# A change to a kernel

A Trainium2 kernel in raw Bass. Each change is traced through the code before it is run; then its result is given, and at the end why.

## The inputs

From the reference program:

~~~python
D_MODEL = 1024
BATCH = 1
SEQ = 1024
DEPTH = 1
N_MEM = 256
D_MIX = D_MODEL
D_A = D_MIX // 4
D_B = D_MIX // 4
D_C = D_MIX // 2
H_A = 4
H_B = 4
H_C = 4
DH_A = D_A // H_A
DH_B = D_B // H_B
DH_C = D_C // H_C
CHUNK = 128
CONV_B = 31
CONV_C = 4
CONV_F = 3
N_XHEADS = 4
DH_X = D_MODEL // N_XHEADS
D_FF = ((8 * D_MODEL // 3 + 255) // 256) * 256
D_IN = 2 * D_A + 2 * D_B + 2 * D_C + 2 * H_C
RMS_EPS = 1e-6
LN_EPS = 1e-5
CHUNK_2 = 64
D_MIX_2 = D_MODEL
SWA_HEAD_DIM = 64
SWA_HEADS = (D_MIX_2 // 2) // SWA_HEAD_DIM
SWA_KV_HEADS = 2
SWA_WIDTH = SWA_HEADS * SWA_HEAD_DIM
SWA_KV_WIDTH = SWA_KV_HEADS * SWA_HEAD_DIM
WINDOW = 128
WINDOW_CHUNKS = WINDOW // CHUNK_2
HGRN_HEAD_DIM = 128
HGRN_WIDTH = D_MIX_2 - SWA_WIDTH
HGRN_HEADS = HGRN_WIDTH // HGRN_HEAD_DIM
IN_SIZES = (SWA_WIDTH, SWA_KV_WIDTH, SWA_KV_WIDTH,
            HGRN_WIDTH, HGRN_WIDTH, HGRN_WIDTH, HGRN_WIDTH)
D_IN_2 = sum(IN_SIZES)
IN_SPLITS = [int(v) for v in np.cumsum(IN_SIZES)[:-1]]
def setup_inputs(seed=0):
    out = dict(first_inputs(seed))
    for name, value in second_inputs(seed + 1).items():
        if name != "x":
            out[name + "_2"] = value
    return out
def setup_inputs(seed=0):
    import zlib
    import numpy as np
    out = dict(_drawn_inputs(seed))
    spreads = {}
    factors = {'b_igate': 42.587,
     'ln_a_g': 8.0,
     'ln_a_b': 8.0,
     'conv_b_b': 2.668,
     'gn_b_g': 5.74,
     'gn_b_b': 4.96,
     'conv_c_b': 2.8,
     'hn_c_g': 5.831,
     'skip_c': 8.0,
     'norm_x_g': 8.0,
     'norm_mem_g': 8.0,
     'norm_ffn_g': 3.353,
     'conv_f_b': 4.245,
     'sinks_2': 64.0,
     'hgrn_lb_2': 6.256}
    for name, (base, spread) in spreads.items():
        noise = np.random.default_rng([zlib.crc32(name.encode()), seed]).standard_normal(out[name].shape)
        drawn = base * np.exp(spread * noise) if base else spread * noise
        out[name] = __import__('jax').numpy.asarray(drawn.astype(out[name].dtype))
    for name, factor in factors.items():
        out[name] = (out[name] * factor).astype(out[name].dtype)
    return out
~~~

## The kernel

This version passes the check below. Parts that the changes do not touch are left out, as marked.

~~~python
from contextlib import ExitStack
import numpy as np
import concourse.bass as bass
from concourse import mybir
F32 = mybir.dt.float32
F32R = mybir.dt.float32r
U32 = mybir.dt.uint32
ACT = mybir.ActivationFunctionType
ALU = mybir.AluOpType
AX = mybir.AxisListType.X
P = 128
T = 1024
D = 1024
KT = D // P
HALF = 512
CH = 128
NCH = T // CH
MEM = 256
# ... lines 19 to 25 left out
BLOCKED = FC - 1
ROUNDS = 2
ROUND = BLOCKED // ROUNDS
STEPS = 7
# ... lines 30 to 36 stand in the diff
          ("z2", 38, 38), ("out2", 16, 16), ("q2", 16, 16), ("xo2", 16, 16), ("ffn2a", 4, 4),
          ("ffn2", 6 * FC, FF_EVACUATED)]
BLOCK0, PROD0 = {}, {}
# ... lines 40 to 46 left out
for _n in range(22):
# ... lines 48 to 68 left out
AGAIN = 28
# ... lines 70 to 75 left out
for _name, _n in COLS:
# ... lines 77 to 83 left out
for _name, _n in CONSTS:
# ... lines 85 to 101 left out
AT_FFN = {"ffn1": 0, "ffn2": 1}
class Seven:
    def __init__(self, name):
        n = AT_FFN[name]
# ... lines 106 to 115 stand in the diff
        return self.first_quarters + 16 * BLOCKED + u + 1
    def last_quarters(self, n):
        return self.first_quarters + 24 * BLOCKED + n
# ... lines 119 to 121 left out
        return self.first_evacuated + 8 * BLOCKED + 4 + n
    def last_added(self, n):
# ... lines 124 to 129 stand in the diff
        return c * 6 + (self.first_copied - 6 + n)
    def summed(self, c, n):
        return c * 8 + (self.first_summed - 8 + n)
    def down_summed(self, n):
        return self.first_summed + 8 * BLOCKED + n
    def loaded(self, c, unit):
        return c * 32 + 16 * (self.first_loaded - 2 + unit + 1)
    def hidden(self, c, n):
        return c * 2 + (self.first_gate + n)
    def stored(self, c, j):
        return c * 32 + 16 * (self.first_stored + j + 1)
# ... lines 141 to 156 stand in the diff
def x_loaded(k, n):
    return 16 * n + 16 * TILES_OF[k] * ROUNDS * max(0, n - 2)
# ... lines 159 to 170 left out
def program(nc, ap):
    ctx = ExitStack()
    with ctx:
        semaphores = {}
        def s(name):
            if name not in semaphores:
                semaphores[name] = ctx.enter_context(nc.semaphore(name))
            return semaphores[name]
# ... lines 179 to 333 left out
        down_hi, down_lo = ring_hi, ring_lo
# ... lines 335 to 339 left out
        lower = lambda v, k: v[:, k, 0:HALF]
# ... lines 341 to 362 left out
        by_o = lambda v: v.rearrange("p (a o i) -> p a o i", a=2, o=2)
# ... lines 364 to 371 left out
        down_source = lambda name, s_, i: (a11(i), a12(i), spare_w(name, i), a21(i), a11(i), a12(i), a22(i))[s_]
        factor_source = lambda name, s_, i: (b11(i), b21(i), spare_x(name, i), b11(i), b12(i), b22(i), b21(i))[s_]
        down_slot = lambda u: (u + 2) % 4
        factor_hi = [act_hi[:, n, 0:HALF] for n in range(4)]
        factor_lo = [act_lo[:, n, 0:HALF] for n in range(4)]
        block = ctx.enter_context(nc.Block())
        @block.sync
        def _(sp):
            def load(b, slot):
                sp.dma_start(w_raw[:, slot, :], ap["wstream"][b]).then_inc(s(f"weights_loaded{slot}"), 16)
            def loads(first, end, shift=0):
                with sp.Fori(first, end, 2) as b:
                    for j in range(2):
                        sp.wait_ge(s("weights_split"), b + j - 1)
# ... lines 386 to 388 left out
            def reordered(first, end):
                for b in range(first, end):
                    sp.wait_ge(s("weights_split"), b - 1)
                    load(stream_block(b), b % 2)
            def parts(name):
                of, again, n0 = Seven(name), AGAIN if name == "ffn2" else 0, AT_FFN[name]
                def fetch(n, at):
                    c = slice(HALF * (n % 2), HALF * (n % 2) + HALF)
                    sp.dma_start(part[n], ap["wstream"][at][:, c]).then_inc(s(f"part_loaded{n}"), 16)
                def store_hidden(c, j):
                    sp.wait_ge(s("ff_hidden"), of.hidden(c, j + 1))
                    sp.dma_start(parked_hidden[c * 2 + j], W[:, 16 + j, :]).then_inc(s("hidden_stored"), 16)
# ... lines 401 to 419 stand in the diff
                    k, _n = tile_loaded(n0, "first", i, r)
# ... lines 421 to 427 stand in the diff
                    to = hidden_second[i] if second else hidden_first[i]
                    sp.dma_start(to, halves(parked_hidden[2 * (ROUND * r + i) + second])).then_inc(s(f"x_in{k}"), 16)
                sp.wait_ge(s("weights_split"), of.b0 - 1)
                fetch(0, of.b0 - again)
                fetch(1, of.b0 - again)
                sp.wait_ge(s("weights_split"), of.b0)
# ... lines 434 to 441 left out
                sp.wait_ge(s("hidden_stored"), of.stored(ROUND - 1, 1))
                for product, first, second in ((2, (0, 1), ()), (3, (2, 3), ()), (4, (4,), (0, 1))):
                    sp.wait_ge(s("product_quarters"), of.quarters(FC - 1, 8 + product))
# ... lines 445 to 449 left out
                sp.wait_ge(s("product_quarters"), of.quarters(FC - 1, 8 + 6))
# ... lines 451 to 453 left out
                sp.wait_ge(s("product_quarters"), of.quarters(FC - 1, 16))
                for i in range(1, ROUND):
                    down_tiles_lower(i, 0)
                sp.wait_ge(s("hidden_stored"), of.stored(BLOCKED - 1, 1))
                for r in range(1, ROUNDS):
                    u0 = STEP_UNITS * (r - 1)
                    for i in range(ROUND):
# ... lines 461 to 472 stand in the diff
                for n in range(4):
                    fetch(n, of.b0 - again + 6 * BLOCKED + n // 2)
                sp.sem_inc(s("weights_loaded0"), 48 * BLOCKED + 16)
                sp.sem_inc(s("weights_loaded1"), 48 * BLOCKED + 16)
                sp.wait_ge(s("product_quarters"), of.unit(UNITS - 1))
# ... lines 478 to 482 left out
            sp.dma_start(m2_hi[:, :, :].bitcast(F32), parked_m2[:, 0:KT, :]).then_inc(s("mem_in"), 16)
            sp.dma_start(m2_lo[:, :, :].bitcast(F32), parked_m2[:, KT:2 * KT, :]).then_inc(s("mem_in"), 16)
            reordered(z0, z0 + 2)
            sp.wait_ge(s("product_quarters"), 4 * z0)
            sp.dma_start(const("swa_rest", 640), ap["consts"][:, CST["swa_rest"]:CST["swa_rest"] + 640]).then_inc(s("mem_in"), 16)
            reordered(z0 + 2, f2)
            parts("ffn2")
            for k in range(KT):
                sp.dma_start(W[:, 8 + k, :], ap["parked"][:, k, :]).then_inc(s(f"x_in{k}"), 16)
            for half in range(2):
                c = half_of(half)
                for k in range(KT):
                    n = KT // 2 * half + k // 2
                    if k % 2:
                        sp.wait_ge(*h_made("pf", n + 1))
                    else:
                        sp.wait_ge(s("parts_copied"), Seven("ffn2").copied(FC, n + 1))
                    sp.dma_start(ap["out"][:, k, c], W[:, k, c]).then_inc(s("stored"), 16)
        @block.gpsimd
        def _(pool):
# ... lines 503 to 505 left out
            def split(b, turn, slot, low_only=False, used=None):
                if low_only:
                    pool.wait_ge(s("kv_high"), low_only(b) + 1)
                else:
                    pool.wait_ge(s(f"weights_loaded{slot}"), 16 * (turn + 1))
                    if not isinstance(b, int) or b >= 2:
                        pool.wait_ge(s("product_quarters"), 4 * (b - 1 if used is None else used + 1))
                    pool.tensor_tensor(w_hi[:, slot, :], w_raw[:, slot, :], zeros, ALU.add)\
                        .then_inc(s("weights_high"), 1)
                    pool.wait_ge(s("weights_high"), b + (1 - made_elsewhere[0]))
                pool.tensor_tensor(w_lo[:, slot, :], w_raw[:, slot, :], w_hi[:, slot, :].bitcast(F32),
                                   ALU.subtract).then_inc(s("weights_split"), 1)
            made_elsewhere = [0]
            def relay(first, end, count0):
                pool.wait_ge(s("weights_split"), first)
# ... lines 521 to 555 left out
            def parts(name):
                of = Seven(name)
                def low(c, n):
                    pool.wait_ge(s("parts_high"), of.high(c, n))
                    slot = RING[(n - 1) % 7]
                    pool.tensor_tensor(ring_lo[slot], part_source[(n - 1) % 7], ring_hi[slot].bitcast(F32), ALU.subtract)\
                        .then_inc(s("parts_split"), 1)
                def chunk(c, first=False):
                    for pair in range(2):
# ... lines 565 to 567 left out
                        pool.tensor_tensor(part[2], part[0], part[2], ALU.subtract).then_inc(s("parts_summed"), 1)
                        low(c, n + 2)
                        if first and not pair:
                            pool.wait_ge(s("product_quarters"), of.first_quarters)
# ... lines 572 to 578 stand in the diff
                        pool.tensor_tensor(part[1], part_sum[:, :], part[1], ALU.subtract).then_inc(s("parts_summed"), 1)
                        low(c, n + 4)
                        low(c, n + 5)
                        low(c, n + 6)
# ... lines 583 to 606 stand in the diff
                    source, slot = part[u - UNITS] if u >= UNITS else down_source(name, *unit_of(u)[1:]), down_slot(u)
                    pool.wait_ge(s("parts_high"), of.down_high(u))
                    low_, high_ = (down_lo[slot], down_hi[slot]) if u >= UNITS else (by_o(down_lo[slot]), by_o(down_hi[slot]))
                    pool.tensor_tensor(low_, source, high_.bitcast(F32), ALU.subtract).then_inc(s("parts_split"), 1)
# ... lines 611 to 621 stand in the diff
            def split_between(b, high, low, free):
                pool.wait_ge(s(f"weights_loaded{b % 2}"), 16 * (b // 2 + 1))
                pool.wait_ge(*free)
                pool.tensor_tensor(high, w_raw[:, b % 2, :], zeros, ALU.add).then_inc(s("weights_high"), 1)
                pool.wait_ge(s("weights_high"), b + (1 - made_elsewhere[0]))
                pool.tensor_tensor(low, w_raw[:, b % 2, :], high.bitcast(F32), ALU.subtract).then_inc(s("weights_split"), 1)
# ... lines 628 to 650 left out
        def _(pe):
# ... lines 652 to 744 left out
            def half_tile(b, out, half, ready=None, free=None, beside=None, each=None, done=("product_quarters", 4)):
# ... lines 746 to 970 left out
                third_tile(3).then_inc(s("product_quarters"), 4)
# ... lines 972 to 1033 left out
                        half_tile(b + j, ff_slots[j][:, half_of(half)], half, half_operand("ffn2", half) if j == 0 else None,
                                  (s("evacuated"), PROD0["xo2"] + 15 + half) if j == 0 else None, beside,
                                  (lambda k: square_of(k - 1) if k else None) if (half, j) == (1, 0) else None)
# ... lines 1037 to 1041 left out
            def ffn(name):
                b, p = BLOCK0[name], PROD0[name]
                def up(b, p, par, after_two=None, ready=None, beside=None, first=False):
                    for j in range(4):
                        if first and j == 3:
                            pe.wait_ge(*norm("roots", name, 1, 1))
                        project(b + j, p + j, (par + j) % 2, ff_slots[j], act_hi, act_lo, T, ready if j == 0 else None,
                                beside if j == 0 else None, 2 if first and j < 2 else 4)
                        if j == 1 and after_two:
                            after_two()
                of = Seven(name)
                factors = of.factors_low
# ... lines 1054 to 1060 stand in the diff
                        for i, (a, x) in enumerate(((ring_hi, hi), (ring_hi, lo), (ring_lo, hi))):
                            last = pe.matmul(out, a[slot][:, w], x(k), start=(start and k == 0 and i == 0), stop=(k == 3 and i == 2),
                                             skip_group_check=not start)
                    last.then_inc(s("product_quarters"), done)
                lower_half = hi_lower, lo_lower
                lower_second = lambda k: lower(act_hi, 4 + k), lambda k: lower(act_lo, 4 + k)
                upper_second = lambda k: upper(act_hi, 4 + k), lambda k: upper(act_lo, 4 + k)
                upper_half = hi_upper, lo_upper
                difference = [(lambda k, q=q: diff_hi[:, q, k, :], lambda k, q=q: diff_lo[:, q, k, :]) for q in range(2)]
                third = lambda k: diff3_hi[:, k, :], lambda k: diff3_lo[:, k, :]
                def first_pair():
                    out = lambda n: bank(first_banks[n - 1])
                    first = of.first_evacuated
                    pe.wait_ge(s("evacuated"), first - 3)
# ... lines 1075 to 1083 stand in the diff
                    part_product(1, 5, out(5), *third)
                    pe.wait_ge(s("evacuated"), first)
                    part_product(1, 6, out(6), *upper_second)
                    pe.wait_ge(s("factor_lo"), factors + 16)
                    part_product(1, 7, out(7), *upper_half, done=2)
                def pair(c, j, after_first=False):
# ... lines 1090 to 1103 left out
                    part_product(c, n + 5, chain_, *third, start=False)
                    pe.wait_ge(s("parts_copied"), of.copied(c, 3 * j + 3))
                    part_product(c, n + 6, other, *upper_second, start=False)
                    pe.wait_ge(s("evacuated"), of.evacuated(c, 4 * j + 2))
                    part_product(c, n + 7, chain_, *upper_half, start=False, done=2)
# ... lines 1109 to 1115 stand in the diff
                            pe.wait_ge(s("evacuated"), of.evacuated(BLOCKED, 4 * (g + 1)) if g < 2 else of.added(4 * (g - 2) + o + 1))
                        w = slice(o * P, (o + 1) * P)
                        fresh = s_ in (0, 1, 3) and i == 0
                        for m, (a, v) in enumerate(((down_hi, factor_hi), (down_hi, factor_lo), (down_lo, factor_hi))):
                            last = pe.matmul(step_bank(g, o), a[slot][:, w], v[x], start=(fresh and m == 0),
                                             stop=(i == ROUND - 1 and m == 2), skip_group_check=True)
                    last.then_inc(s("product_quarters"), 1 + (8 * BLOCKED - UNITS if u == UNITS - 1 else 0))
# ... lines 1123 to 1143 left out
                for u in range(UNITS):
                    down_unit(u)
                def last_half(half):
                    t = half_of(half)
# ... lines 1148 to 1154 stand in the diff
                            for m, (a, x) in enumerate(((down_hi, last_g_hi[name]), (down_hi, last_g_lo[name]), (down_lo, last_g_hi[name]))):
                                last = pe.matmul(last_bank(i), a[down_slot(UNITS + n)][:, w], x(k)[:, t], start=(k == 0 and m == 0), stop=(k == 1 and m == 2))
# ... lines 1157 to 1179 left out
                pe.wait_ge(s("factor_lo"), of.factor_low(LAST_LOW) + 2)
                if name == "ffn2":
# ... lines 1182 to 1185 left out
                    for half in range(2):
                        for k in range(0, KT, 2):
# ... lines 1188 to 1194 stand in the diff
                for h in range(2):
                    c = slice(h * HALF, (h + 1) * HALF)
                    last = pe.matmul(out[:, c], ones, tile[:, c], start=True, stop=True)
                last.then_inc(s("fin_totals"), 1)
            def window_scores(u):
# ... lines 1200 to 1205 left out
                for e, c in enumerate(unit_chunks(u)):
                    for m in ((0, 1) if c == 0 else (0,)):
                        for g in range(2):
                            r = slice(64 * g, 64 * g + 64)
                            at = (2 * g + e) * 256 + m * P
# ... lines 1211 to 1224 left out
            def window_values(u):
                pe.wait_ge(s("sw_pT"), u + 1)
                for e, c in enumerate(unit_chunks(u)):
                    at = (c - 2 * (u % 4)) * CH
# ... lines 1229 to 1241 left out
            def z2():
# ... lines 1243 to 1258 left out
                def memory_values(at, n):
                    pe.wait_ge(s("weights_split"), b + at + 1)
                    pe.wait_ge(s("evacuated"), p + at - 1)
# ... lines 1262 to 1452 left out
        def _(act):
# ... lines 1454 to 1644 left out
            def memory(x):
                mem, squared, root_, high, _ = memory_places[x]
# ... lines 1647 to 1694 left out
            def differences_high(name, between=None):
                made = Seven(name).factors_made
                for k in range(4):
                    act.wait_ge(s("factor_made"), made + 4 * k + 1)
                    act.activation(diff_hi[:, 0, k, :], diff[:, 0, k, :], ACT.Copy).then_inc(s("factor_hi"), 1)
                    act.wait_ge(s("factor_made"), made + 4 * k + 3)
# ... lines 1701 to 1703 left out
            def third_high(name):
                made = Seven(name).factors_made
                act.wait_ge(*(norm("roots", "ffn1", 1, 1) if name == "ffn1" else half_total_of("roots", "ffn2", 1)))
                for k in range(4):
                    act.wait_ge(s("factor_made"), made + 4 * k + 2)
                    act.activation(diff3_hi[:, k, :], diff3[:, k, :], ACT.Copy).then_inc(s("factor_hi"), 1)
            def ffn(name, two_tile_function):
# ... lines 1711 to 1718 left out
                def high(c, n):
                    p, i = (n - 1) // 7, (n - 1) % 7
                    if i in (0, 1, 6):
                        act.wait_ge(s(f"part_loaded{(0, 1, 0, 0, 0, 0, 3)[i]}"), of.loaded(c, p))
                    else:
                        act.wait_ge(s("parts_summed"), of.summed(c, 4 * p + (0, 0, 2, 3, 1, 4)[i]))
                    free = (-4, -3, -2, 1, 2, 3, 0)[i]
                    if isinstance(c, int) and (c, n) == (1, 2):
                        free = -4
                    act.wait_ge(s("product_quarters"), of.quarters(c, 8 * p + free))
                    act.activation(ring_hi[RING[i]], part_source[i], ACT.Copy).then_inc(s("parts_high"), 1)
                def copied(c, j, n, times=1):
                    act.wait_ge(s("product_quarters"), of.quarters(c, 8 * j + (1, 3, 4)[n]))
                    kept = W[:, 16 + j, :]
                    if n == 0:
                        act.wait_ge(s("hidden_stored"), of.stored(c + (-1), j))
                    elif n == 2:
                        act.wait_ge(s("ff_hidden"), of.hidden(c, j - 1))
                        if isinstance(c, int) and c == 1:
                            act.wait_ge(s("factor_lo"), of.factors_low + 16)
# ... lines 1739 to 1754 left out
                def down_high(u):
                    slot = down_slot(u)
                    if u < 4:
                        act.wait_ge(s("product_quarters"), of.quarters(BLOCKED, (14, 16, 12, 13)[u]))
                    else:
                        act.wait_ge(s("product_quarters"), of.unit(u - 4))
                    if u >= UNITS:
                        act.wait_ge(s(f"part_loaded{u - UNITS}"), of.loaded(FC, 0))
                        act.activation(down_hi[slot], part[u - UNITS], ACT.Copy).then_inc(s("parts_high"), 1)
# ... lines 1764 to 1773 stand in the diff
                        act.wait_ge(s("product_quarters"), of.quarters(BLOCKED, 9))
                    else:
                        act.wait_ge(s("product_quarters"), of.unit(u - 4))
                    r, s_, i = unit_of(u)
                    if s_ in (0, 1, 5):
# ... lines 1779 to 1785 stand in the diff
                    differences_high(name, lambda k: (high(1, 1), high(1, 2)) if k == 2 else None)
                third_high(name)
                if name == "ffn1":
                    high(1, 1)
                    high(1, 2)
                    gate(0, 0)
                high(1, 3)
                act.wait_ge(s("product_quarters"), of.first_quarters)
                for k in range(4):
                    act.wait_ge(s("factor_made"), of.factors_made + 4 * k + 4)
                    act.activation(upper(act_hi, k), diff4_at(k), ACT.Copy).then_inc(s("factor_hi"), 1)
                high(1, 4)
# ... lines 1798 to 1806 stand in the diff
                    pair(c, 1)
                pair(FC - 1, 0)
                pair(FC - 1, 1, True)
                factor_high(0)
                for u in range(UNITS):
# ... lines 1812 to 1876 left out
            def window_out(u):
                act.wait_ge(s("sw_pv"), u + 1)
                at = slice((u % 4) * 256, (u % 4) * 256 + 256)
                act.activation(W[:, 16 + u // 4, at], sw_turn[:, 0:256], ACT.Copy).then_inc(s("sw_out"), 1)
# ... lines 1881 to 2054 left out
            def in_halves(stage, post, nxt, gain, last_high, made=0):
                b, p = BLOCK0[stage], PROD0[stage]
                def high(u):
                    if u <= last_high:
                        high_of(b + u)
# ... lines 2060 to 2138 left out
        def _(dve):
# ... lines 2140 to 2406 left out
            def memory(x):
                mem, _, root_, high, low_ = memory_places[x]
# ... lines 2409 to 2477 left out
            def ffn(name, conv_tiles):
                cf = cols[:, COL["cf"]:COL["cf"] + 4 * FT].rearrange("p (c j) -> p c j", j=8)
                of = Seven(name)
                def sums_of(k):
# ... lines 2482 to 2490 left out
                    dve.scalar_tensor_tensor(diff[:, 1, k, :], upper(W, 4 + k), col(name, 4 + k), diff[:, 0, k, :], ALU.mult, ALU.add)\
                       .then_inc(s("factor_made"), 1)
                    dve.wait_ge(s("factor_made"), made + 3)
                    dve.scalar_tensor_tensor(diff4_at(k), lower(W, 4 + k), col(name, 4 + k), diff[:, 1, k, :], ALU.mult, ALU.subtract)\
                       .then_inc(s("factor_made"), 1)
                def low_of_difference(q, k):
                    dve.wait_ge(s("factor_made"), of.factors_made + 4 * k + 4)
                    dve.wait_ge(s("factor_hi"), of.factors_high + 4 + 2 * k + q + 1)
                    dve.tensor_tensor(diff_lo[:, q, k, :], diff[:, q, k, :], diff_hi[:, q, k, :].bitcast(F32), ALU.subtract)\
                       .then_inc(s("factor_lo"), 1)
# ... lines 2501 to 2503 left out
                def third_lows(k):
                    dve.wait_ge(s("factor_hi"), of.factors_high + 12 + k + 1)
                    dve.tensor_tensor(diff3_lo[:, k, :], diff3[:, k, :], diff3_hi[:, k, :].bitcast(F32), ALU.subtract)\
                       .then_inc(s("factor_lo"), 1)
                def last_lows():
                    for k in range(4):
                        dve.wait_ge(s("factor_hi"), of.factors_high + 16 + k + 1)
                        dve.tensor_tensor(upper(act_lo, k), diff4_at(k), upper(hi_as_f32, k), ALU.subtract).then_inc(s("factor_lo"), 1)
# ... lines 2512 to 2541 left out
                def first_pair():
# ... lines 2543 to 2545 left out
                    gate, up, kept = gate_tile(name, 0), up_tile(name, 0), W[:, 16, :]
# ... lines 2547 to 2552 left out
                    dve.tensor_tensor(up[:, h1], kept[:, h1], out(5), ALU.add).then_inc(s("evacuated"), 1)
# ... lines 2554 to 2559 left out
                    dve.tensor_tensor(up[:, h0], up[:, h1], out(7), ALU.add).then_inc(s("evacuated"), 1)
                    made(6)
                    dve.tensor_tensor(up[:, h1], up[:, h1], out(4), ALU.subtract).then_inc(s("evacuated"), 1)
                    dve.tensor_tensor(up[:, h0], up[:, h0], rstd[:, h0], ALU.mult).then_inc(s("evacuated"), 1)
# ... lines 2564 to 2569 left out
                def up_second(c, j):
                    dve.wait_ge(s("product_quarters"), of.quarters(c, 8 * j + 5))
                    dve.wait_ge(s("parts_copied"), of.copied(c, 3 * j + 3))
                    up = up_tile(name, j)
                    dve.tensor_tensor(up[:, h1], bank(pair_banks[j][0]), up[:, h1], ALU.subtract).then_inc(s("evacuated"), 1)
# ... lines 2575 to 2581 left out
                def scaled(c, j):
                    gate, up = gate_tile(name, j), up_tile(name, j)
# ... lines 2584 to 2590 left out
                def pair(c, j):
                    before = (c, 0) if j else (c + (-1), 1)
                    scaled(*before)
                    gate_first(c, j)
                    hidden(*before)
# ... lines 2596 to 2629 stand in the diff
                    dve.wait_ge(s("product_quarters"), of.unit(ROUND * (g + 1) - 1))
                    if g:
                        dve.wait_ge(s("evacuated"), of.added(4 * g))
                    elif not conv_tiles:
# ... lines 2634 to 2641 left out
                def last_low(j):
                    dve.wait_ge(s("factor_hi"), of.factor_high(LAST_HIGH) + j + 1)
                    dve.tensor_tensor(last_g_lo[name](j), W[:, 16 + j, :], last_g_hi[name](j).bitcast(F32), ALU.subtract)\
                       .then_inc(s("factor_lo"), 1)
# ... lines 2646 to 2673 left out
                dve.wait_ge(s("factor_lo"), of.factors_low + 16)
# ... lines 2675 to 2840 left out
            def memory_out(n):
# ... lines 2842 to 2847 left out
                if n < 8:
                    at = MEM * (n % 4)
# ... lines 2850 to 3078 left out
def packed_ffn(gate, up, down):
    gate, up = packed(gate), packed(up)
# ... lines 3081 to 3127 left out
    by = {"mix1": columns(v["norm_mix_g"]), "lna_g": columns(v["ln_a_g"]), "lna_b": columns(v["ln_a_b"]),
          "cb_w": columns(v["conv_b_w"].reshape(31, 2, P).transpose(1, 0, 2)),
          "cb_b": columns(v["conv_b_b"]), "gnb_g": columns(v["gn_b_g"]), "gnb_b": columns(v["gn_b_b"]),
          "cc_w": columns(v["conv_c_w"].reshape(4, 4, P).transpose(1, 0, 2)), "cc_b": columns(v["conv_c_b"]),
          "hn_g": columns(v["hn_c_g"]), "skip": columns(v["skip_c"]), "x1": columns(v["norm_x_g"]),
          "mem1": columns(v["norm_mem_g"]), "ffn1": columns(v["norm_ffn_g"]),
# ... lines 3134 to 3160 left out
~~~

## The check

Each version is built for the chip and then run in the instruction-level simulator with its race detector on. The run must end, and the outputs must be finite and agree with the reference within bounds. A version can fail by a data race, a semaphore race, a deadlock, NaN or inf, wrong values, a read of memory that it has not written, or a refusal by the build. The simulator fills memory that was never written with NaN and refuses most reads of bytes that still belong to an earlier tile.

## Change 1, to the kernel above

~~~diff
--- before.py
+++ after.py
@@ -30,7 +30,8 @@
 STEP_UNITS = STEPS * ROUND
 UNITS = ROUNDS * STEP_UNITS
 SUMS = 4 * BLOCKED
-LAST_HIGH, LAST_LOW = 8, 10
+LAST_HIGH, LAST_LOW = 18, 21
+POOL_LOWS = 4
 FF_EVACUATED = 4 + 8 * BLOCKED + 4 + 4 * STEPS * ROUNDS + 8
 STAGES = [("z1", 17, 17), ("out1", 8, 8), ("k1", 8, 8), ("v1", 8, 2), ("q1", 8, 9), ("xo1", 8, 8),
           ("ffn1", 6 * FC, FF_EVACUATED),
@@ -106,10 +107,11 @@
         self.b0 = BLOCK0[name] + 4
         self.first_quarters, self.first_evacuated = 4 * self.b0, PROD0[name] + 4
         self.first_high = (14 * BLOCKED + UNITS + 4) * n
+        self.first_split = (14 * BLOCKED + POOL_LOWS + 4) * n
         self.first_copied, self.first_summed = 6 * BLOCKED * n, (8 * BLOCKED + SUMS) * n
         self.first_loaded, self.first_gate = (2 * BLOCKED + 1) * n, FF0[name]
         self.first_stored = 2 * BLOCKED * n
-        self.factors_high, self.factors_low, self.factors_made = (20 + UNITS + 2) * n, (16 + UNITS + 2) * n, (16 + SUMS) * n
+        self.factors_high, self.factors_low, self.factors_made = (20 + UNITS + 2) * n, (16 + 2 * UNITS - POOL_LOWS + 2) * n, (16 + SUMS) * n
     def quarters(self, c, n):
         return c * 16 + (self.first_quarters - 16 + n)
     def unit(self, u):
@@ -124,6 +126,10 @@
         return self.added(4 * STEPS * ROUNDS) + n
     def high(self, c, n):
         return c * 14 + (self.first_high - 14 + n)
+    def split(self, c, n):
+        return c * 14 + (self.first_split - 14 + n)
+    def down_split(self, u):
+        return self.first_split + 14 * BLOCKED + (u if u < POOL_LOWS else u - UNITS + POOL_LOWS) + 1
     def down_high(self, u):
         return self.first_high + 14 * BLOCKED + u + 1
     def copied(self, c, n):
@@ -141,16 +147,19 @@
     def factor_high(self, u):
         return self.factors_high + 20 + u + 1 + 2 * (u > LAST_HIGH)
     def factor_low(self, u):
-        return self.factors_low + 16 + u + 1 + 2 * (u > LAST_LOW)
+        return self.factors_low + 16 + u + 1 + max(0, u + 1 - POOL_LOWS) + 2 * (u > LAST_LOW)
     def factor_made(self, n):
         return self.factors_made + 16 + n
 def unit_of(u):
     r, s = u // STEP_UNITS, u % STEP_UNITS // ROUND
     return r, s, u % ROUND
-def sum_after(r, s, i):
-    return SUMS // ROUNDS * r + ROUND * (s - 1) + i + 1
-TILE_SEM = {("first", _i): _i for _i in range(5)} | {("second", 0): 5, ("second", 1): 5, ("second", 2): 6, ("second", 3): 7, ("second", 4): 7}
-TILES_OF = [2, 2, 2, 2, 2, 4, 2, 4]
+FACTOR_SUMS = sorted((STEP_UNITS * _r + _at + _i, _n, _r, _i) for _r in range(ROUNDS) for _n in range(4) for _i in range(ROUND)
+                     for _at in (((5, 7, 15, 25), (0, 5, 15, 25))[min(_r, 1)][_n],))
+FACTOR_SUM_AT = {(_n, _r, _i): _at + 1 for _at, (_u, _n, _r, _i) in enumerate(FACTOR_SUMS)}
+def down_sum_at(n, r, i):
+    return SUMS // ROUNDS * r + (2 * i + n if n < 2 else n * ROUND + i) + 1
+TILE_SEM = {("first", _i): _i for _i in range(5)} | {("second", _i): 5 + (_i > 1) for _i in range(5)} | {("lower", _i): 7 for _i in range(5)}
+TILES_OF = [2, 2, 2, 2, 2, 2, 3, 5]
 def tile_loaded(ffn, kind, i, r):
     k = TILE_SEM[kind, i]
     return k, 32 + 16 * TILES_OF[k] * (ROUNDS * ffn + r + 1) + 16 * ffn
@@ -401,19 +410,23 @@
                 def pair(c, j, first=False):
                     at = c * 6 + (of.b0 - again - 6)
                     gate, up = ((1, 3), (6, 8))[j]
-                    sp.wait_ge(s("parts_split"), of.high(c, 7 * j + 4))
+                    sp.wait_ge(s("parts_split"), of.split(c, 7 * j + 4))
                     fetch(0, at + gate)
-                    sp.wait_ge(s("parts_split"), of.high(c, 7 * j + 5))
+                    sp.wait_ge(s("parts_split"), of.split(c, 7 * j + 5))
                     fetch(2, at + up)
-                    sp.wait_ge(s("parts_split"), of.high(c, 7 * j + 6))
+                    sp.wait_ge(s("parts_split"), of.split(c, 7 * j + 6))
                     fetch(1, at + gate)
                     if first:
+                        sp.wait_ge(s("parts_split"), of.split(c, 7 * j + 7))
+                        fetch(3, at + up)
                         store_hidden(0, 0)
+                        store_hidden(0, 1)
+                        return
                     if j:
                         store_hidden(c, 0)
                     else:
                         store_hidden(c + (-1), 1)
-                    sp.wait_ge(s("parts_split"), of.high(c, 7 * j + 7))
+                    sp.wait_ge(s("parts_split"), of.split(c, 7 * j + 7))
                     fetch(3, at + up)
                 def down_tiles(i, r):
                     at = of.b0 - again + 6 * (ROUND * r + i) + 4
@@ -421,7 +434,7 @@
                     sp.dma_start(down_upper[i], halves(ap["wstream"][at])).then_inc(s(f"x_in{k}"), 16)
                 def down_tiles_lower(i, r):
                     at = of.b0 - again + 6 * (ROUND * r + i) + 5
-                    k, _n = tile_loaded(n0, "second", i, r)
+                    k, _n = tile_loaded(n0, "lower", i, r)
                     sp.dma_start(down_lower[i], halves(ap["wstream"][at])).then_inc(s(f"x_in{k}"), 16)
                 def hidden_tiles(i, r, second):
                     k, _n = tile_loaded(n0, "second" if second else "first", i, r)
@@ -461,12 +474,11 @@
                         sp.wait_ge(s("factor_lo"), of.factor_low(u0 + 4 * ROUND + i))
                         hidden_tiles(i, r, 0)
                     for i in range(ROUND):
-                        sp.wait_ge(s("parts_split"), of.down_high(u0 + 5 * ROUND + i))
+                        sp.wait_ge(s("factor_lo"), of.factor_low(u0 + 5 * ROUND + i))
                         down_tiles(i, r)
                     for i in range(ROUND):
                         sp.wait_ge(s("factor_lo"), of.factor_low(u0 + 6 * ROUND + i))
                         hidden_tiles(i, r, 1)
-                        sp.wait_ge(s("parts_split"), of.down_high(u0 + 6 * ROUND + i))
                         down_tiles_lower(i, r)
                 sp.wait_ge(s("parts_summed"), of.down_summed(SUMS))
                 sp.wait_ge(s("factor_made"), of.factor_made(SUMS))
@@ -572,7 +584,7 @@
                         pool.wait_ge(s("part_loaded3"), of.loaded(c, pair))
                         pool.wait_ge(s("parts_summed"), of.summed(c, m + 1))
                         pool.tensor_tensor(part_sum[:, :], part[3], part[2], ALU.subtract).then_inc(s("parts_summed"), 1)
-                        pool.wait_ge(s("parts_split"), of.high(c, n + 2))
+                        pool.wait_ge(s("parts_split"), of.split(c, n + 2))
                         pool.wait_ge(s("parts_summed"), of.summed(c, m + 2))
                         pool.tensor_tensor(part[0], part_sum[:, :], part[0], ALU.add).then_inc(s("parts_summed"), 1)
                         low(c, n + 3)
@@ -583,24 +595,27 @@
                         if first and not pair:
                             pool.wait_ge(s("factor_made"), of.factors_made + 8)
                         low(c, n + 7)
-                def down_sum(r, s_, i):
-                    n = sum_after(r, s_, i)
-                    if s_ == 1:
-                        pool.wait_ge(s("parts_split"), of.down_high(STEP_UNITS * r + i))
-                        k, count = tile_loaded(AT_FFN[name], "second", i, r)
+                def down_sum(n, r, i):
+                    if n == 0:
+                        if STEP_UNITS * r + i >= POOL_LOWS:
+                            pool.wait_ge(s("factor_lo"), of.factor_low(STEP_UNITS * r + i))
+                        else:
+                            pool.wait_ge(s("parts_split"), of.down_split(i))
+                        k, count = tile_loaded(AT_FFN[name], "lower", i, r)
                         pool.wait_ge(s(f"x_in{k}"), count)
                         ins = pool.tensor_tensor(a11(i), a11(i), a21(i), ALU.subtract)
-                    elif s_ == 2:
+                    elif n == 1:
                         if not r and not i:
                             pool.wait_ge(s("ff_hidden"), of.hidden(BLOCKED, 2))
                             pool.wait_ge(s("product_quarters"), of.quarters(BLOCKED, 16))
-                        pool.wait_ge(s("parts_summed"), of.down_summed(sum_after(r, 1, i)))
+                        pool.wait_ge(s("parts_summed"), of.down_summed(down_sum_at(0, r, i)))
                         ins = pool.tensor_tensor(spare_w(name, i), a22(i), a11(i), ALU.subtract)
-                    elif s_ == 3:
+                    elif n == 2:
+                        pool.wait_ge(s("product_quarters"), of.unit(STEP_UNITS * r + 7 + i))
                         ins = pool.tensor_tensor(a21(i), a21(i), a22(i), ALU.add)
                     else:
-                        pool.wait_ge(s("parts_split"), of.down_high(STEP_UNITS * r + ROUND + i))
-                        pool.wait_ge(s("parts_summed"), of.down_summed(sum_after(r, 2, i)))
+                        pool.wait_ge(s("product_quarters"), of.unit(STEP_UNITS * r + 15 + i))
+                        pool.wait_ge(s("parts_summed"), of.down_summed(down_sum_at(1, r, i)))
                         ins = pool.tensor_tensor(a12(i), a12(i), spare_w(name, i), ALU.subtract)
                     ins.then_inc(s("parts_summed"), 1)
                 def down_low(u):
@@ -611,11 +626,19 @@
                 chunk(1, True)
                 with pool.Fori(2, FC) as c:
                     chunk(c)
-                for u in range(UNITS + 4):
-                    if u + 1 < UNITS and 1 <= unit_of(u + 1)[1] <= 4:
-                        down_sum(*unit_of(u + 1))
+                for u in range(POOL_LOWS):
                     down_low(u)
-                pool.wait_ge(s("parts_split"), of.down_high(UNITS + 3))
+                for r in range(ROUNDS):
+                    for i in range(ROUND):
+                        down_sum(0, r, i)
+                        down_sum(1, r, i)
+                    for i in range(ROUND):
+                        down_sum(2, r, i)
+                    for i in range(ROUND):
+                        down_sum(3, r, i)
+                for n in range(4):
+                    down_low(UNITS + n)
+                pool.wait_ge(s("parts_split"), of.down_split(UNITS + 3))
                 pool.sem_inc(s("weights_split"), 6 * BLOCKED + 2)
                 made_elsewhere[0] += 6 * BLOCKED + 2
             parts("ffn1")
@@ -1054,7 +1077,7 @@
                 hi_lower, lo_lower = lambda k: lower(act_hi, k), lambda k: lower(act_lo, k)
                 hi_upper, lo_upper = lambda k: upper(act_hi, k), lambda k: upper(act_lo, k)
                 def part_product(c, n, out, hi, lo, start=True, done=1):
-                    pe.wait_ge(s("parts_split"), of.high(c, n))
+                    pe.wait_ge(s("parts_split"), of.split(c, n))
                     slot = RING[(n - 1) % 7]
                     for k in range(4):
                         w = slice(k * P, (k + 1) * P)
@@ -1075,9 +1098,9 @@
                     part_product(1, 1, out(1), *lower_half)
                     part_product(1, 2, out(2), *lower_second)
                     pe.wait_ge(s("evacuated"), first - 2)
+                    pe.wait_ge(s("factor_lo"), factors + (4 if name == "ffn2" else 8))
+                    part_product(1, 3, out(3), *difference[1])
                     pe.wait_ge(s("factor_lo"), factors + 8)
-                    part_product(1, 3, out(3), *difference[1])
-                    pe.wait_ge(s("factor_lo"), factors + (12 if name == "ffn2" else 8))
                     part_product(1, 4, out(4), *difference[0])
                     pe.wait_ge(s("factor_lo"), factors + 12)
                     pe.wait_ge(s("evacuated"), first - 1)
@@ -1109,7 +1132,8 @@
                 def down_unit(u):
                     r, s_, i = unit_of(u)
                     g, slot, x = STEPS * r + s_, down_slot(u), u % 4
-                    pe.wait_ge(s("parts_split"), of.down_high(u))
+                    if u < POOL_LOWS:
+                        pe.wait_ge(s("parts_split"), of.down_split(u))
                     pe.wait_ge(s("factor_lo"), of.factor_low(u))
                     for o in range(4):
                         if not i:
@@ -1148,7 +1172,7 @@
                     for o in range(KT):
                         n, i = o // 2, KT * half + o
                         if half == 0 and o % 2 == 0:
-                            pe.wait_ge(s("parts_split"), of.down_high(UNITS + n))
+                            pe.wait_ge(s("parts_split"), of.down_split(UNITS + n))
                         pe.wait_ge(s("evacuated"), of.added(4 * (STEPS * ROUNDS - (i < 4))) if i < 6 else of.last_added(i - 5))
                         for k in range(2):
                             w = slice((2 * (o % 2) + k) * P, (2 * (o % 2) + k + 1) * P)
@@ -1188,7 +1212,7 @@
                             add_residual(half, k)
                     return
                 for n in range(4):
-                    pe.wait_ge(s("parts_split"), of.down_high(UNITS + n))
+                    pe.wait_ge(s("parts_split"), of.down_split(UNITS + n))
                     down_half(down_slot(UNITS + n), n, lambda o: (ff_slots[o % 4], of.added(4 * (STEPS * ROUNDS - (o < 2))) if o < 4 else
                                                                   of.last_added(o - 3)), last_g_hi[name], last_g_lo[name])
             def total(out, tile):
@@ -1764,10 +1788,10 @@
                         return
                     r, s_, i = unit_of(u)
                     if s_ in (0, 1, 6):
-                        k, count = tile_loaded(AT_FFN[name], "second" if s_ == 6 else "first", i, r)
+                        k, count = tile_loaded(AT_FFN[name], "lower" if s_ == 6 else "first", i, r)
                         act.wait_ge(s(f"x_in{k}"), count)
                     else:
-                        act.wait_ge(s("parts_summed"), of.down_summed(sum_after(r, (0, 0, 2, 3, 1, 4)[s_], i)))
+                        act.wait_ge(s("parts_summed"), of.down_summed(down_sum_at((0, 0, 1, 2, 0, 3)[s_], r, i)))
                     act.activation(by_o(down_hi[slot]), down_source(name, s_, i), ACT.Copy).then_inc(s("parts_high"), 1)
                 def factor_high(u):
                     if u < 4:
@@ -1779,7 +1803,7 @@
                         k, count = tile_loaded(AT_FFN[name], "second" if s_ else "first", i, r)
                         act.wait_ge(s(f"x_in{k}"), count)
                     else:
-                        act.wait_ge(s("factor_made"), of.factor_made(sum_after(r, (0, 0, 2, 1, 3, 0, 4)[s_], i)))
+                        act.wait_ge(s("factor_made"), of.factor_made(FACTOR_SUM_AT[(0, 0, 1, 0, 2, 0, 3)[s_], r, i]))
                     act.activation(factor_hi[u % 4], factor_source(name, s_, i), ACT.Copy).then_inc(s("factor_hi"), 1)
                 if name == "ffn2":
                     load(ap["parked"][:, :, HALF:T], W[:, 0:8, HALF:T], "mem_in")
@@ -1798,9 +1822,10 @@
                 if name == "ffn2":
                     gate(0, 0)
                 gate(0, 1)
-                for n in range(5, 11):
+                for n in range(5, 10):
                     high(1, n)
                 copied(1, 0, 0, 3)
+                high(1, 10)
                 pair(1, 1)
                 with act.Fori(2, FC - 1) as c:
                     pair(c, 0)
@@ -2596,34 +2621,39 @@
                     up_second(c, j)
                     gate_second(c, j)
                     up_first(c, j)
-                def factor_sum(r, s_, i):
-                    n = sum_after(r, s_, i)
-                    if s_ == 1:
-                        dve.wait_ge(s("factor_lo"), of.factor_low(STEP_UNITS * r + i))
+                def factor_sum(n, r, i):
+                    if n == 0:
                         ins = dve.tensor_tensor(b11(i), b12(i), b11(i), ALU.subtract)
-                    elif s_ == 2:
+                    elif n == 1:
                         if not r and not i:
-                            dve.wait_ge(s("parts_split"), of.high(BLOCKED, 14))
+                            dve.wait_ge(s("parts_split"), of.split(BLOCKED, 14))
                             dve.wait_ge(s("product_quarters"), of.quarters(BLOCKED, 16))
                             dve.wait_ge(s("ff_hidden"), of.hidden(BLOCKED, 2))
                         k, count = tile_loaded(AT_FFN[name], "second", i, r)
                         dve.wait_ge(s(f"x_in{k}"), count)
-                        dve.wait_ge(s("factor_made"), of.factor_made(sum_after(r, 1, i)))
+                        dve.wait_ge(s("factor_made"), of.factor_made(FACTOR_SUM_AT[0, r, i]))
                         ins = dve.tensor_tensor(spare_x(name, i), b22(i), b11(i), ALU.subtract)
-                    elif s_ == 3:
+                    elif n == 2:
                         ins = dve.tensor_tensor(b12(i), b22(i), b12(i), ALU.subtract)
                     else:
-                        dve.wait_ge(s("factor_lo"), of.factor_low(STEP_UNITS * r + ROUND + i))
-                        dve.wait_ge(s("factor_made"), of.factor_made(sum_after(r, 2, i)))
+                        dve.wait_ge(s("factor_made"), of.factor_made(FACTOR_SUM_AT[1, r, i]))
                         ins = dve.tensor_tensor(b21(i), b21(i), spare_x(name, i), ALU.subtract)
                     ins.then_inc(s("factor_made"), 1)
                 def factor_low(u):
                     r, s_, i = unit_of(u)
-                    if u + 1 < UNITS and 1 <= unit_of(u + 1)[1] <= 4:
-                        factor_sum(*unit_of(u + 1))
+                    if u >= POOL_LOWS:
+                        slot = down_slot(u)
+                        dve.wait_ge(s("parts_high"), of.down_high(u))
+                        dve.tensor_tensor(by_o(down_lo[slot]), down_source(name, s_, i), by_o(down_hi[slot]).bitcast(F32), ALU.subtract)\
+                           .then_inc(s("factor_lo"), 1)
                     dve.wait_ge(s("factor_hi"), of.factor_high(u))
                     dve.tensor_tensor(factor_lo[u % 4], factor_source(name, s_, i), factor_hi[u % 4].bitcast(F32), ALU.subtract)\
                        .then_inc(s("factor_lo"), 1)
+                    for at, n, r_, i_ in FACTOR_SUMS:
+                        if at == u:
+                            if n in (0, 3):
+                                dve.wait_ge(s("factor_lo"), of.factor_low(u))
+                            factor_sum(n, r_, i_)
                 def step_added(g):
                     r, s_ = g // STEPS, g % STEPS
                     o0, half = ((0, 0), (0, 0), (0, 1), (4, 1), (4, 1), (0, 1), (4, 0))[s_]
~~~

### Trace

1. The diff, hunk by hunk.
- `LAST_HIGH, LAST_LOW` go from 8, 10 to 18, 21; `POOL_LOWS = 4`.
- `first_split`, `split`, `down_split`: new counts for `parts_split`; `factors_low` and `factor_low` recount `factor_lo`.
- `FACTOR_SUMS`, `down_sum_at` reorder the sums; `TILE_SEM`, `TILES_OF` regroup `x_in5..7`.
- SP `pair`: waits renamed; the first pair stores hidden 0 and 1, then returns.
- SP reload: `down_tiles` and `down_tiles_lower` now wait on `factor_lo`.
- Pool: `down_sum` gets new waits; `down_low` runs only for u<4 and the last four.
- PE: `first_pair` waits become factors+4/+8; `down_unit` drops `parts_split` for u≥4.
- ACT: new indices; `high(1, 10)` moves behind `copied(1, 0, 0, 3)`.
- DVE: takes over `down_lo` for u≥4; the sums move behind the low of unit `at`.

2. Constants. `TILE_SEM` runs over `range(5)`, so ROUND=5, BLOCKED=10, STEP_UNITS=35, UNITS=70, SUMS=40. This fits `8 * BLOCKED - UNITS` = 10 ≥ 0.

3. Do the `parts_split` counts agree? Pool increments 14·10 times in chunks, 4 for u=0..3, 4 for u=70..73: 148, equal to `14 * BLOCKED + POOL_LOWS + 4`. `down_split(0)`=141, `(3)`=144, `(70)`=145, `(73)`=148. They agree.

4. `factor_lo`, relative to `factors_low+16`. u=0..3 give 1..4. u=4 increments twice, 5 then 6, and `factor_low(4)`=4+1+1=6. u=21: 22+18=40. u=22: 23+19+2=44, which needs the two `last_low` increments after u=21. u=69: 70+66+2=138. The total 16+138=154 equals `16 + 2*70 - 4 + 2`. The place of `last_low` and its ACT partner is left out; both loops are unchanged while the constants change, so the placement is not visible here. Both writes of a unit lie at or below `factor_low(u)`, so PE's single wait covers `down_lo` and `factor_lo`.

5. Is the DVE write of `down_lo[slot]` safe against PE's read in unit u−4? DVE waits `parts_high ≥ down_high(u)`, and ACT's `down_high` first waits `of.unit(u - 4)`; slot (u+2)%4 is the same for u−4. Closed through ACT. Both inputs are SBUF views that Pool used with the same shapes.

6. `x_in` counts. `x_in5`: hidden second 0,1 → 2. `x_in6`: hidden second 2,3,4 → 3. `x_in7`: five lower tiles → 5. These match `[..., 2, 3, 5]`. Waits are for a whole group. Round 1 issues behind `factor_low(30+i)`, long after the round-0 waiters, which precede those units. SP issues the round-1 group without depending on round-1 units, so no cycle forms.

7. Reload waits. `down_tiles(i, 1)` overwrites a11, a12 after `factor_low(25+i)`. The last readers are step 4 (a11, unit 20+i) and step 5 (a12, unit 25+i), now on DVE, after ACT's high. Pool's sums 0, 1, 3 precede through `parts_summed`. `down_tiles_lower` waits `factor_low(30+i)`: a22 is read in unit 30+i, and by Pool sum 2, which ACT waited for in unit 15+i. Closed.

8. Pool sums. `down_sum_at`: n=0 gives 1,3,…,9; n=1 gives 2,…,10; n=2 gives 11..15; n=3 gives 16..20; round 1 adds 20. That is the loop's order.
- n=0 overwrites a11(i) after unit 35r+i's low: `down_split(i)` for i<4 in round 0, else `factor_low`.
- n=1 writes `spare_w(i)`. In round 1 its old readers, unit 10+i and sum 3, precede `factor_low(35+i)`.
- n=2 overwrites a21(i), read by sum 0; ACT waited for sum (1,r,·) only from unit 10. `of.unit(35r+7+i)` at i=0 is unit 7. Does that order Pool's earlier read in sum (0,r,0)? Pool itself waited `parts_summed ≥ down_sum_at(0,r,i)` in n=1, which closes it.
- n=3 overwrites a12(i) after `unit(15+i)`, beyond unit 5+i's reads.

9. Cycle? Unit 10 needs sum (1,r,0), count 2. Unit 15+i needs (2,i), which waits unit 7+i. Unit 25+i needs (3,i), which waits unit 15+i. Pool's `(0,0,4)` needs DVE unit 4. Every wait points to an earlier unit.

10. DVE sums. Round 0: n=0 at 5..9, n=1 at 7..11, n=2 at 15..19, n=3 at 25..29. Round 1: 35..39, 40..44, 50..54, 60..64. ACT needs n=1 at unit 10+i, n=0 at 15+i, n=2 at 20+i, n=3 at 30+i, each later than `at`. Sorting by (u, n) equals DVE's emission order, so `FACTOR_SUM_AT` counts correctly.
- n=0 writes b11(i) after `factor_lo ≥ factor_low(at)`, at ≥ the reading unit 35r+i. It reads b12(i); b12's load was previously covered only by the step-0 wait on "first", and `hidden_first[i]` loads two halves, consistent with b11, b12.
- n=1 writes `spare_x(i)` behind `factor_made` of (0,r,i).
- n=2 overwrites b12(i), read by n=0, which n=1's wait covered; it reads b22, loaded per n=1's `x_in` wait. Unit 20+i reads it later.
- n=3 overwrites b21(i), read in unit 5+i, covered by `factor_low(25+i)`.
All close on a printed wait.

11. PE `first_pair`. For ffn1 both waits are +8, as before. For ffn2 `difference[1]` now waits +4 and `difference[0]` +8, where the passing code had +8 and +12. `low_of_difference(q, k)` increments `factor_lo` once each; the third operand still waits +12 and the upper +16. There are 16 increments in four groups. Twelve counts hold q0, q1 and third, so +8/+12 fits an order such as third, q=1, q=0, or merely conservative waits over q=1, q=0, third. The DVE lines that call `low_of_difference` and `third_lows` (2646–2673) are left out and the diff does not change them. The ffn2-only +12 in the passing code suggests that `diff_lo[:, 0]` completes late for ffn2. On ACT, however, `differences_high` precedes `third_high`, which waits for the second half's roots, favouring differences first. The printed lines do not settle it; a +4 wait is safe only if all four q=1 lows come first.

12. SP first pair. Both hidden stores now sit after `fetch(3, ...)`; `hidden_stored` gains one increment here unless the left-out caller (434–441) accounts for it. In the passing code `first` stored (0,0) and then, for j=0, `store_hidden(c-1, 1)` = (0,1): the same two stores, so the count holds. They only move after a wait on `split(1,7)`, which does not depend on them. `high(1, 10)` needs quarters(1, 8−2) and summed counts; moving it later behind `copied(1,0,0,3)`, which waits quarters(1,1) and `stored(0,0)`, adds no cycle, since parts 1..9 are already high.

13. Weighing. Counts, reload waits and both sum reorderings close on printed lines. The riskiest new access that closes is DVE's write of `down_lo[slot]`, ordered by `dve.wait_ge(s("parts_high"), of.down_high(u))`. The open point is step 11: both ffn2 waits fall by four with no change to the producer. The passing constant, specialised to 12 for ffn2 while ffn1 needs 8, indicates that the eighth count does not yet cover `diff_lo[:, 0]` in ffn2; PE would then read `diff_lo` unordered against DVE's write. That is possible, not shown. The deadlock-free remainder and ACT's differences-first order make the lowered waits at least as likely to be exact. The forecast is a narrow pass, with a data race on `diff_lo` as the first alternative.

Verdict before the run: it passes the check (chance of passing: 57 in 100).

### Result

The version failed with a semaphore race.

~~~text
SemaphoreRace: Activation (I-12586) waits for semaphore $109 hidden_stored >= 16, which can be met by SP (I-164) (incremented it to 16) and also by SP (I-166) (incremented it to 32): on hardware the wait may pass after either.
~~~

## Trying a fix

ACT's wait is `of.stored(0, 0)` = 16 in `copied(1, 0, 0, 3)`. SP's I-164 and I-166 are, in line with their counts, `store_hidden(0, 0)` to 16 and `store_hidden(0, 1)` to 32. The second waits only for `ff_hidden`, neither for the first store nor for ACT. Before, both stores preceded `fetch(3, at + up)`, and ACT reached the wait after `high(1, 10)`, whose sum needs that fetch; that chain likely shielded the wait. The change put the stores behind the fetch and `high(1, 10)` behind `copied`, removing it. The wait must count both increments: `stored(0, 1)` = 32, or 352 in ffn2. This keeps both new orders. Later stores, `(1, 0)` onwards, wait for hidden tiles that are likely made after the matching copies.

~~~diff
--- before.py
+++ after.py
@@ -1756,5 +1756,5 @@
                     kept = W[:, 16 + j, :]
                     if n == 0:
-                        act.wait_ge(s("hidden_stored"), of.stored(c + (-1), j))
+                        act.wait_ge(s("hidden_stored"), of.stored(c + (-1), 1 if isinstance(c, int) and c == 1 else j))
                     elif n == 2:
                         act.wait_ge(s("ff_hidden"), of.hidden(c, j - 1))
~~~

At 32 no uncounted store remains before the wait: `store_hidden(1, 0)` needs a hidden tile computed from the copied data. No cycle is expected, since the passing kernel already reached this copy only after SP had issued both stores. No count or space changes. The remaining risk is a second fault that this one hid, chiefly the lowered `factor_lo` waits in ffn2 and the left-out place of `last_low`. Chance of passing: 69 in 100.

The patched version passed the check.

The run confirms that counting both stores clears the race; it was not run on a chip. The patch cures the fault and keeps both reorderings. It gives up the overlap of the first copy into `W[:, 16, :]` with the second store, which reads `W[:, 17, :]`. A wait between the two stores on SP was another place. The shielding chain and the order of later stores rest partly on left-out lines, and no run tested them alone.

## Why change 1 failed

When a wait counts a DMA's increment that the waiter does not already know to have landed, another DMA's increment that it does not count is safe only if it is ordered after the wait or after the counted increments. The Trainium skill, "DMA: Bandwidth & Descriptors", says that two DMAs in flight can mix their increments, and that an increment lands after its engine's earlier writes, which likely protected the old order. On a chip, an early pass could let ACT overwrite `kept` while the first store reads it.

The trace in hindsight. Step 12 stood at the fault and closed it on the wrong questions: "the same two stores, so the count holds" and "adds no cycle". It checked totals and deadlock, and never asked which increments can meet the wait on `stored(0,0)`, although `store_hidden` shows only an `ff_hidden` wait before each DMA.

Step 12 also says that `hidden_stored` "gains one increment here". It does not, as the step's own count of two stores before and after shows. The step did see that the stores "now sit after `fetch(3, ...)`", but it did not ask what their old place before that fetch had ordered. It took up the move of `high(1, 10)` as a deadlock question and did not ask what its old place had ordered. Both moves are printed.

Step 13 named a race on `diff_lo` from step 11 as the first alternative. The patched version keeps those `+4`/`+8` waits and the simulator reported no race there, so the inference that step 13 drew from the old constant did not hold in that run. Neither version was run on a chip. The counts of steps 3, 4 and 6 recount correctly.

One side remark of the trace is false, and it did not make the fault. Step 6 says that the waiters of round 0 precede the loads of round 1. For `x_in7`, ACT waits for the count of round 0 again in units 31 to 34, after `factor_low(30)` has let SP issue the first load of round 1. Those waits are covered because the same count was already waited for in unit 30. Step 10 says that `b21(i)` is read in unit 5+i. By `factor_source`, that unit does read `b21(i)`, and `b21(i)` is also the source in unit 30+i.

To carry over. When a change reorders DMAs that share a semaphore, or moves the instructions around a wait on it, compute each wait value that lies below the total in flight. Check that each increment which the wait does not count is ordered after the wait, or after the increments which it counts, or that the waiter already knows the counted ones to have landed.
